# A change to a kernel

A Trainium2 kernel in raw Bass. Each change is traced through the code before it is run; then its result is given, and at the end why.

## The inputs

From the reference program:

~~~python
D_MODEL = 1024
BATCH = 1
SEQ = 1024
DEPTH = 1
DEC_BATCH = 8
DEC_SEQ = 16
PAST_LEN = 512
CHUNK = 64
PLE_DIM = 256
EPS = 1e-6
N_BRANCH = 3
SC_WIDTH = D_MODEL
SC_KERNEL = 3
SSM_INNER = 2 * D_MODEL
SSM_HEAD_DIM = 64
SSM_HEADS = SSM_INNER // SSM_HEAD_DIM
SSM_GROUPS = 4
SSM_STATE = 128
SSM_CONV = 4
SSM_CONV_DIM = SSM_INNER + 2 * SSM_GROUPS * SSM_STATE
CF_WIDTH = D_MODEL
CF_KERNEL = 31
FF_DIM = 2816
FF_KERNEL = 3
OFF_SC = N_BRANCH * D_MODEL
OFF_Z = OFF_SC + 3 * SC_WIDTH
OFF_XBC = OFF_Z + SSM_INNER
OFF_DT = OFF_XBC + SSM_CONV_DIM
OFF_CF = OFF_DT + SSM_HEADS
N_IN = OFF_CF + 2 * CF_WIDTH
kernel_name = "hybrid_streaming_encoder_step"
~~~

The reference program's inputs, by name, type and shape:

~~~text
x_prompt: float32 [1, 1024, 1024]
x_sample: float32 [8, 16, 1024]
p_prompt: float32 [1, 1, 1024, 256]
p_sample: float32 [1, 8, 16, 256]
state_short_conv: float32 [1, 8, 2, 1024]
state_ssm_conv: float32 [1, 8, 3, 3072]
state_ssm: float32 [1, 8, 32, 64, 128]
state_cf_conv: float32 [1, 8, 30, 1024]
state_ffn_conv: float32 [1, 8, 2, 5632]
g_mix: float32 [1, 1024]
w_in: float32 [1, 1024, 13344]
sc_conv_w: float32 [1, 3, 1024]
w_sc_out: float32 [1, 1024, 1024]
ssm_conv_w: float32 [1, 4, 3072]
ssm_conv_b: float32 [1, 3072]
ssm_dt_bias: float32 [1, 32]
ssm_a_log: float32 [1, 32]
ssm_d: float32 [1, 32]
ssm_norm_g: float32 [1, 2048]
w_ssm_out: float32 [1, 2048, 1024]
cf_conv_w: float32 [1, 31, 1024]
cf_conv_b: float32 [1, 1024]
cf_ln_g: float32 [1, 1024]
cf_ln_b: float32 [1, 1024]
w_cf_out: float32 [1, 1024, 1024]
w_o: float32 [1, 1024, 1024]
g_ffn: float32 [1, 1024]
w_up: float32 [1, 1024, 5632]
ff_conv_w: float32 [1, 3, 5632]
ff_conv_b: float32 [1, 5632]
w_down: float32 [1, 2816, 1024]
g_ple: float32 [1, 1024]
w_ple_gate: float32 [1, 1024, 1024]
w_ple_proj: float32 [1, 256, 1024]
g_final: float32 [1024]
~~~

## The kernel

This version passes the check below. Parts that the changes do not touch are left out, as marked.

~~~python
from contextlib import ExitStack, contextmanager
import concourse.bass as bass
from concourse import mybir
F32 = mybir.dt.float32
F32R = mybir.dt.float32r
ALU = mybir.AluOpType
ACT = mybir.ActivationFunctionType
ds = bass.ds
P = 128
D = 1024
TP = 1024
NS, TS = 8, 16
T = TP + NS * TS
NB, BW = 3, T // 3
KD = D // P
HEADS, HD, GROUPS, NST = 32, 64, 4, 128
# ... lines 17 to 39 left out
STEPS = {
    "pool_steps": (("stage_zero", 2), ("eps_done", 1), ("ident_done", 1), ("ones_done", 1), ("v_pads", 1), ("vs_zero", 1), ("pads1", 2), ("ssd_consts", 7), ("pads2", 2)),
    "dve_steps": (("cf_state", 1), ("tables", 1), ("cf_new", 2), ("dt_one_plus", 1), ("dt_done", 2), ("conv_new", 2), ("ssd_region", 1), ("rstd_done", 5), ("ff_new", 1)),
# ... lines 43 to 52 left out
def gemm_phases():
    out = []
    out.append(("cf", 8, "N", [("w_in", 0, 8, OFF_CF + D, P), ("w_in", 0, 8, OFF_CF, P)]))
    out.append(("xbc", 4, "N", [("w_in", 0, 8, OFF_XBC + t * P, 6 * P) for t in range(6)]))
    out.append(("dt", 1, "N", [("w_in", 0, 8, OFF_DT, 0)]))
    sc = []
    for h in range(2):
        for part in (1, 2, 0):
            sc.append(("w_in", 0, 8, OFF_SC + part * D + h * P, 2 * P))
    out.append(("sc", 4, "N", sc))
# ... lines 63 to 65 left out
    out.append(("gate", 4, "N", [("w_in", 0, 8, 2 * D + t * P, 2 * P) for t in range(2)]))
# ... lines 67 to 71 left out
    first = 0
    for p, n in enumerate(FF_PARTS):
        out.append((f"up{p}", n, "N", [("w_up", 0, 8, (first + a * FK) * P, P) for a in range(2)]))
        out.append((f"dn{p}", 4, "M", [("w_down", first, n, t * P, 2 * P) for t in range(2)]))
        first += n
    out.append(("ple", 8, "N", [("w_ple_gate", 0, 8, 0, P), ("w_ple_proj", 0, 2, 0, P)]))
# ... lines 78 to 81 left out
        for step, adds in steps:
# ... lines 83 to 86 left out
def past(name):
    return shared(name)[1]
class Done:
# ... lines 90 to 94 left out
    def wait(self, but=0):
# ... lines 96 to 101 left out
    def loop(self, n, per):
        first = self.n
        with self.eng.Fori(0, n) as i:
            self.i, self.per = i, per
            yield i
            assert self.n - first == per, f"{self.n - first} instructions in an iteration"
        self.i, self.n = None, first + n * per
# ... lines 109 to 117 left out
def build(nc, A, O):
    with ExitStack() as ctx:
# ... lines 120 to 124 left out
        def step(name):
            return S(shared(name)[0])
# ... lines 127 to 139 left out
        w_raw = [take(f"w_raw{s}", KD * P)[0] for s in range(2)]
        w_hi = [take(f"w_hi{s}", KD * P, F32R)[0] for s in range(2)]
# ... lines 142 to 190 left out
        after = [small(f"after{m}", P) for m in range(2)]
# ... lines 192 to 215 left out
        PS = ctx.enter_context(nc.psum_tensor("PS", [P, 8, 512], F32))
# ... lines 217 to 243 left out
        for name, n, operand, body in gemm_phases():
            phases[name] = (n, operand, body, q)
            q += n * len(body)
        n_tiles = q
        def first(name):
            return phases[name][3]
        def body_len(name):
            return len(phases[name][2])
        w_loaded = [S("w_loaded0"), S("w_loaded1")]
        w_hi_done = S("w_hi_done")
# ... lines 254 to 256 left out
        def wait_tile(eng, q):
            eng.wait_ge(tile_done, q + 2)
        def freed(name, t):
            qb = first(name) + t
            return qb % 2, qb // 2 + 2, body_len(name) // 2
# ... lines 262 to 264 left out
        def free(name, t):
            return ps_free[(first(name) + t) % 2]
        def last_free(name, s):
            end = first(name) + phases[name][0] * body_len(name)
            return (end + 1 - s) // 2 + 1
        def slot(name, t):
            return (first(name) + t) % 2
        SIDE_BANK = 5
# ... lines 273 to 295 left out
        def _(sp):
            def load_w(name, t, i):
                n, _, body, qb = phases[name]
                weight, k0, nk, col, step = body[t]
                s = slot(name, t)
                sp.wait_ge(w_lo_done, i * len(body) + qb + t + 1)
                src = W[weight][:, k0:k0 + nk, ds(i * step + col, P)]
                sp.dma_start(w_raw[s][:, 0:nk * P].rearrange("p (k n) -> p k n", k=nk), src).then_inc(w_loaded[s], 16)
            for t in range(2):
                load_w("cf", t, 0)
# ... lines 306 to 323 left out
            def after_loads(name):
                if name == "xbc0":
                    sp.wait_ge(step("cf_new"), past("cf_new") + 2)
                if name[:3] == "xbc" and name != "xbc3":
# ... lines 328 to 335 left out
                if name == "side0":
# ... lines 337 to 345 left out
            for name, (n, operand, body, qb) in phases.items():
# ... lines 347 to 349 left out
                if name == "xbc":
                    for z in range(n):
                        for t in range(len(body)):
                            load_w(name, t, z)
                        after_loads(f"xbc{z}")
                    continue
                with sp.Fori(1 if name == "cf" else 0, n) as i:
                    for t in range(len(body)):
# ... lines 358 to 363 left out
        def _(pe):
            pe.sem_inc(tile_done, 1)
            pe.sem_inc(S("y_ps"), 2)
            def operand_count(name):
                if name in ("ya", "yc", "yb1", "yb2", "wo"):
                    return step(f"{name}_op"), past(f"{name}_op") + 1
                if name in ("up0", "ple"):
# ... lines 371 to 374 left out
            def tile(name, t, i):
                split, before = operand_count(name)
                n, operand, body, qb = phases[name]
                nk = body[t][2]
                s = slot(name, t)
                x_hi, x_lo = (p_hi, p_lo) if body[t][0] == "w_ple_proj" else (n_hi, n_lo) if operand == "N" else (m_hi, m_lo)
                pe.wait_ge(w_lo_done, i * len(body) + qb + t + 3)
                fs, fb, per = freed(name, t)
                pe.wait_ge(ps_free[fs], i * per + fb - 1)
                for k in range(nk):
                    if split is not None and t == 0:
                        pe.wait_ge(split, before + k + 1)
                    w_h, w_l = (x[:, k * P:(k + 1) * P] for x in (w_hi[s], w_lo[s]))
                    for w, x, z in ((w_h, x_hi, 0), (w_h, x_lo, 1), (w_l, x_hi, 2)):
                        for b in range(NB):
                            at_ = k * T + b * BW
                            last = pe.matmul(PS[:, 3 * s + b, 0:BW], w, x[:, at_:at_ + BW],
                                             start=(k == 0 and z == 0), stop=(k == nk - 1 and z == 2))
                last.then_inc(tile_done, 1)
            def side_unit(name, t, i, u):
                _, _, body, qb = phases[name]
                s = slot(name, t)
                if u == 0:
                    pe.wait_ge(w_lo_done, i * 2 + qb + t + 3)
                    fs, fb, per = freed(name, 1 - t)
                    pe.wait_ge(ps_free[fs], i * per + fb - (per if t == 0 else 0))
                else:
                    pe.wait_ge(S("side_out"), i * 4 + (8 if name == "side1" else 0) * 2 + 2 * t + u)
                for k in range(KD):
                    w_h, w_l = (x[:, k * P:(k + 1) * P] for x in (w_hi[s], w_lo[s]))
                    for w, x, z in ((w_h, n_hi, 0), (w_h, n_lo, 1), (w_l, n_hi, 2)):
                        at_ = k * T + u * BW
                        last = pe.matmul(PS[:, SIDE_BANK, 0:BW], w, x[:, at_:at_ + BW],
                                         start=(k == 0 and z == 0), stop=(k == KD - 1 and z == 2))
                last.then_inc(tile_done if u == 2 else S("side_ps"), 1)
            def product(name):
                n, operand, body, qb = phases[name]
# ... lines 412 to 414 left out
                with pe.Fori(0, n) as i:
                    for t in range(len(body)):
                        tile(name, t, i)
            pe.wait_ge(step("ident_done"), past("ident_done") + 1)
            for c in range(9):
# ... lines 420 to 424 left out
                for k in range(KD):
                    last = pe.transpose(PS[:, 4 * b + k // 4, (k % 4) * P:(k % 4 + 1) * P],
                                        x_tok[:, c * D + k * P:c * D + (k + 1) * P], ident[:, :])
                last.then_inc(S("xt_done"), 1)
                pe.wait_ge(S("xn_done"), c + 1)
                for k in range(KD):
                    last = pe.transpose(PS[:, 4 * b + 2 + k // 4, (k % 4) * P:(k % 4 + 1) * P],
                                        xn_tok[b][:, k * P:(k + 1) * P], ident[:, :])
                last.then_inc(S("xnt_done"), 1)
            pe.wait_ge(S("n_ready"), 9)
            pe.wait_ge(S("xt_evac"), 9)
            product("cf")
            product("xbc")
            product("dt")
            product("sc")
            for s in range(2):
                pe.wait_ge(ps_free[s], last_free("sc", s))
            pe.wait_ge(step("ssd_consts"), past("ssd_consts") + 7)
            pe.wait_ge(step("dt_done"), past("dt_done") + 2)
            for m, src in enumerate((dt_t, da_t)):
                for c in range(9):
                    last = pe.transpose(PS[:, m, c * HEADS:(c + 1) * HEADS], src[0:HEADS, c * P:(c + 1) * P],
                                        ident[0:HEADS, 0:HEADS])
            last.then_inc(step("dt_tok_ps"), 1)
            def block_head(sample, c, b):
# ... lines 450 to 453 left out
                for m, w in enumerate((tri[sample], after[sample])):
                    last = pe.matmul(PS[:, 4, m * HEADS:(m + 1) * HEADS], w[:, :], da_cur[:, :], start=True, stop=True)
                last.then_inc(S("acs_ps"), 1)
                for g in range(GROUPS):
                    last = pe.transpose(PS[:, 7, g * P:(g + 1) * P], blk[:, (16 + g) * P:(17 + g) * P], ident[:, :])
                for g in range(GROUPS):
                    last = pe.matmul(PS[:, 6, g * P:(g + 1) * P], blk[:, (16 + g) * P:(17 + g) * P],
                                     blk[:, (20 + g) * P:(21 + g) * P], start=True, stop=True)
                last.then_inc(S("b_ps"), 1)
                for j in range(16):
                    last = pe.transpose(PS[:, j // 4, (j % 4) * P:(j % 4 + 1) * P], blk[:, j * P:(j + 1) * P], ident[:, :])
                last.then_inc(S("x_ps"), 1)
            def cum_rows(sample, g, b0):
                for r in range(HG):
                    h = g * HG + r
                    last = pe.matmul(PS[:, b0 + r // 4, (r % 4) * P:(r % 4 + 1) * P],
                                     da_cur[:, h:h + 1].to_broadcast([P, P]), tri[sample][:, :], start=True, stop=True)
                last.then_inc(S("cum_ps"), 1)
            def prompt_block(i, b):
                c = 2 * i + b
                block_head(0, c, b)
                side_unit("side0", b, i, 0)
# ... lines 476 to 478 left out
                side_unit("side0", b, i, 1)
                for g in range(GROUPS):
# ... lines 481 to 487 left out
                    for r in range(HG):
# ... lines 489 to 491 left out
                        last = pe.matmul(o, h_t[:, h * HD:(h + 1) * HD], ec[g % 2][:, r * P:(r + 1) * P],
                                         start=False, stop=True)
                    last.then_inc(S("y_ps"), 1)
# ... lines 495 to 500 left out
                side_unit("side0", b, i, 2)
# ... lines 502 to 506 left out
            for j in range(16):
                last = pe.transpose(PS[:, j // 4, (j % 4) * P:(j % 4 + 1) * P], h_t[:, j * P:(j + 1) * P], ident[:, :])
            last.then_inc(step("hout_ps"), 1)
# ... lines 510 to 513 left out
            for h in range(HEADS):
                r = h % 2
                last = pe.matmul(PS[64 * r:64 * r + 64, 7, h // 2 * NS:(h // 2 + 1) * NS],
                                 da_cur[:, h:h + 1].to_broadcast([P, HD]), sel[:, :], start=True, stop=True)
            last.then_inc(step("ea_ps"), 1)
            for g in range(GROUPS):
# ... lines 520 to 524 left out
                for u in range(2):
                    side_unit("side1", 0, g, u)
# ... lines 527 to 532 left out
                for r in range(HG):
                    h = g * HG + r
                    o = PS[64 * (r % 2):64 * (r % 2) + 64, 7, (r // 2) * P:(r // 2 + 1) * P]
                    last = pe.matmul(o, xdt[:, h * HD:(h + 1) * HD], lm[0][:, r * P:(r + 1) * P],
                                     start=(r < 2), stop=True, skip_group_check=True)
                for pr in range(4):
                    j = 4 * g + pr
# ... lines 540 to 542 left out
                    for b in range(NS):
                        last = pe.transpose(PS[:, 2 + b // 4, (b % 4) * P:(b % 4 + 1) * P],
                                            s_in[j % 2][:, b * P:(b + 1) * P], ident[:, :])
                    last.then_inc(S("st_ps"), 1)
                    if pr == 0:
# ... lines 548 to 553 left out
                    for z in range(2):
                        last = pe.matmul(PS[:, z, :], xdd[:, j * P:(j + 1) * P], b_msk[:, z * 512:(z + 1) * 512],
                                         start=True, stop=True)
                    last.then_inc(S("sb_ps"), 1)
                    side_unit("side1", (pr + 2) // 3, g, (pr + 2) % 3)
                    pe.wait_ge(S("st_done"), j + 1)
                    for r in range(2):
                        for b in range(NS):
                            o = PS[64 * r:64 * r + 64, 7, pr * P + b * TS:pr * P + (b + 1) * TS]
                            e = (2 * pr + r) * P + b * TS
                            last = pe.matmul(o, s_t[:, b * P + r * HD:b * P + (r + 1) * HD], ec[0][:, e:e + TS],
                                             start=False, stop=True, skip_group_check=True)
                    last.then_inc(S("ys_ps"), 1)
            pe.wait_ge(S("y_done"), 37)
            pe.wait_ge(S("sout_done"), 16)
            for s in range(2):
                pe.wait_ge(ps_free[s], last_free("side1", s))
# ... lines 571 to 587 left out
            product("gate")
# ... lines 589 to 594 left out
            for p, n in enumerate(FF_PARTS):
                product(f"up{p}")
# ... lines 597 to 599 left out
            for c in range(9):
                if c >= 2:
                    pe.wait_ge(S("p_op"), c - 1)
                for k in range(2):
                    last = pe.transpose(PS[:, 6 + c % 2, k * P:(k + 1) * P],
                                        p_tok[:, c * PLE + k * P:c * PLE + (k + 1) * P], ident[:, :])
                last.then_inc(S("p_ps"), 1)
# ... lines 607 to 609 left out
            product("ple")
            pe.wait_ge(S("fin_done"), 9)
            for c in range(9):
# ... lines 613 to 615 left out
                for k in range(KD):
                    last = pe.transpose(PS[:, 2 * b + k // 4, (k % 4) * P:(k % 4 + 1) * P],
                                        h_fin[:, k * T + c * P:k * T + (c + 1) * P], ident[:, :])
                last.then_inc(S("fin_ps"), 1)
        @block.scalar
        def _(act):
            own = Done(act, S("act_own"))
            for s in range(2):
                act.sem_inc(ps_free[s], 1)
# ... lines 625 to 633 stand in the diff
            def store(name, dst, src):
                act.dma_start(dst, src).then_inc(S(name), 16)
            act.dma_start(g_row[:, :], A["g_mix"][0].rearrange("(a n) -> a n", a=1).to_broadcast([P, D]))\
                .then_inc(step("small_in"), 16)
            act.dma_start(dtb[0:HEADS, :], A["ssm_dt_bias"][0].rearrange("(n a) -> n a", a=1)).then_inc(step("small_in"), 16)
            act.dma_start(a_neg[0:HEADS, :], A["ssm_a_log"][0].rearrange("(n a) -> n a", a=1)).then_inc(step("small_in"), 16)
            for r in range(2):
                src = A["ssm_d"][0].rearrange("(a j r) -> a r j", a=1, r=2)[:, r, :]
                act.dma_start(d_col[64 * r:64 * r + 64, :], src.to_broadcast([64, 16]),
                              allow_slow_non_contiguous=True).then_inc(step("small_in"), 16)
            for z, (lo, hi) in enumerate(X_LOADS):
# ... lines 645 to 652 stand in the diff
                own.do(act.activation(x_junk[:, :], x_tok[:, c * D:(c + 1) * D], ACT.Square, accum_out=x_ms[:, c:c + 1]))
                act.activation(x_ms[:, 9 + c:10 + c], x_ms[:, c:c + 1], ACT.Sqrt, bias=eps[:, 0:1], scale=1.0 / D)\
                    .then_inc(S("x_rms"), 1)
            def x_out(c):
                b = c % 2
                act.wait_ge(S("xt_done"), c + 1)
                if c >= 2:
                    act.wait_ge(S(f"xt_store{b}"), 16 * (c // 2))
                act.activation(xt_out[b][:, :], flat(4 * b, 2), ACT.Copy).then_inc(S("xt_evac"), 1)
# ... lines 662 to 664 left out
                act.wait_ge(S("xnt_done"), c + 1)
                act.activation(n_hi[:, :].rearrange("p (k n) -> p k n", k=KD)[:, :, c * P:(c + 1) * P],
                               flat(4 * b + 2, 2).rearrange("p (k n) -> p k n", k=KD), ACT.Copy).then_inc(S("nhi_done"), 1)
            x_square(0)
            x_square(1)
            for c in range(9):
                x_out(c)
                if c + 2 < 9:
                    x_square(c + 2)
# ... lines 674 to 684 stand in the diff
                w = t_cf[:, ds(c * 32 + CK - 1, 1)]
                bias = t_cf[:, ds(c * 32 + CK, 1)]
                act.activation(v_acc[:, 0:TP], cols(v_in, c * CFW + CPAD, TP), ACT.Identity, bias=bias, scale=w)
                act.activation(tail(v_acc[:, TP:T]), seqs(v_in, c * CFW, CPAD), ACT.Identity, bias=bias, scale=w)\
                    .then_inc(S("cf_tap"), 1)
            def cf_out(c):
                act.wait_ge(S("cf_conv"), c + 1)
                store("v_store", chunk(v_d, c), v_acc[:, :])
            act.wait_ge(step("tables"), past("tables") + 1)
# ... lines 694 to 703 stand in the diff
                        act.activation(dst, src, ACT.Copy)
                    act.wait_ge(S(f"xbc_store{t % 2}"), i * 48 + 16 * (t // 2 + 1))
                    act.activation(tile3(wide[:, acc:acc + T]), pset(slot("xbc", t)), ACT.Identity,
                                   scale=t_xbc[:, ds(i * 192 + t * 32 + TC_TAPS + 3, 1)],
                                   bias=t_xbc[:, ds(i * 192 + t * 32 + TC_BIAS, 1)]).then_inc(free("xbc", t), 1)
                    act.wait_ge(S("xbc_conv"), j + 3)
                    act.activation(wide[:, acc:acc + T], wide[:, acc:acc + T], ACT.Silu).then_inc(S("xbc_silu"), 1)
                    act.wait_ge(S("xbc_silu"), j + 1)
# ... lines 712 to 719 stand in the diff
            act.wait_ge(step("cf_new_out"), past("cf_new_out") + 16 * 36)
            own.do(act.activation(row0[0:HEADS, :], dt_t[0:HEADS, :], ACT.Abs))
            own.do(act.activation(row0[0:HEADS, :], row0[0:HEADS, :], ACT.Exp, scale=-1.0))
            act.activation(a_neg[0:HEADS, :], a_neg[0:HEADS, :], ACT.Exp).then_inc(step("dt_exp"), 1)
            act.wait_ge(step("dt_one_plus"), past("dt_one_plus") + 1)
            act.activation(da_t[0:HEADS, :], row1[0:HEADS, :], ACT.Ln).then_inc(step("dt_log"), 1)
# ... lines 726 to 742 stand in the diff
                        w = t_sc[:, ds(i * 64 + h * 32 + TB_TAPS + 2, 1)]
                        act.activation(wide[:, acc:acc + TP], wide[:, wcol(h) + PAD:wcol(h) + PAD + TP],
                                       ACT.Identity, scale=w)
# ... lines 746 to 751 stand in the diff
                        if t == 5:
                            cf_out(i + 4)
            act.wait_ge(S("cf_summed"), 9)
            act.dma_start(vs_d[:, :], v_sum[:, :]).then_inc(step("vs_store"), 16)
            act.wait_ge(S("v_store"), 16 * 9)
            act.wait_ge(S("xbc_store0"), 16 * 13)
            act.wait_ge(S("xbc_store1"), 16 * 13)
            act.wait_ge(step("vs_store"), past("vs_store") + 16)
            act.wait_ge(step("ssd_region"), past("ssd_region") + 1)
# ... lines 761 to 764 left out
                return y_d.rearrange("(k p) n -> p k n", p=P)[:, 4 * g:4 * g + 4, ds(c * P, P)]
            def side_out(name, t, i, u):
                chunks = 8 if name == "side1" else 0
                if u < 2:
                    act.wait_ge(S("side_ps"), i * 4 + 2 * (chunks + t) + u + 1)
                else:
                    wait_tile(act, i * 2 + t + first(name))
                if u == 0:
                    act.wait_ge(S("side_store"), i * 32 + 16 * (chunks + t + 1))
# ... lines 774 to 779 stand in the diff
                act.wait_ge(S("acs_ps"), c + 1)
                act.wait_ge(S("blk_done"), c + 1)
                act.wait_ge(S("acs_done"), c + 1)
                act.activation(dec_col[:, :], PS[:, 4, HEADS:2 * HEADS], ACT.Exp).then_inc(S("dec_done"), 1)
                act.wait_ge(S("b_ps"), c + 1)
                act.activation(b_tok[:, :], PS[:, 7, :], ACT.Copy).then_inc(S("btok_done"), 1)
            def exp_rows(k, par):
                act.wait_ge(S("cum_ps"), k + 1)
                act.wait_ge(S("y_ps"), k + 1)
                act.activation(ec[par][:, :], flat(2 * par, 2), ACT.Exp).then_inc(S("e_done"), 1)
            def exp_diffs(k, par):
                act.wait_ge(S("diff_done"), k + 1)
                act.activation(lm[par][:, :], lm[par][:, :], ACT.Exp).then_inc(S("l_done"), 1)
            load_block(0, 0)
            with act.Fori(0, 4) as i:
                for b in range(2):
                    c = i * 2 + b
                    act.wait_ge(S("blk_done"), c + 1)
# ... lines 798 to 804 stand in the diff
                    for g in range(2):
                        exp_diffs(c * 4 + g, g)
                    side_out("side0", b, i, 1)
                    for g in range(GROUPS):
                        act.wait_ge(S("y_done"), c * 4 + g + 2)
                        store(f"y_store{g % 2}", y_rows(c, g), y_out[g % 2][:, :].rearrange("p (j n) -> p j n", j=4))
                        if g + 2 < GROUPS:
                            exp_rows(c * 4 + g + 2, g % 2)
                            exp_diffs(c * 4 + g + 2, g % 2)
                    side_out("side0", b, i, 2)
            act.wait_ge(step("hout_ps"), past("hout_ps") + 1)
            act.activation(h_out[:, :], flat(0, 4), ACT.Copy).then_inc(step("hout_done"), 1)
# ... lines 817 to 827 left out
            load_state(1)
            ssd_head(8)
            act.wait_ge(step("ea_ps"), past("ea_ps") + 1)
            act.activation(ea_seq[:, :], PS[:, 7, 0:P], ACT.Exp).then_inc(step("ea_done"), 1)
            for g in range(GROUPS):
                k = 32 + g
                act.wait_ge(S("cum_ps"), k + 1)
                if g:
                    act.wait_ge(S("ys_ps"), 4 * g)
# ... lines 837 to 843 stand in the diff
                    side_out("side1", 0, g, u)
                for pr in range(4):
                    j = 4 * g + pr
                    act.wait_ge(S("st_ps"), j + 1)
                    if j:
# ... lines 849 to 856 stand in the diff
                    if j + 2 < 16:
                        load_state(j + 2)
                act.wait_ge(S("y_done"), 34 + g)
                store(f"y_store{g % 2}", y_rows(8, g), y_out[g % 2][:, :].rearrange("p (j n) -> p j n", j=4))
            act.wait_ge(S("y_store0"), 16 * 19)
            act.wait_ge(S("y_store1"), 16 * 19)
            for b in range(2):
                act.wait_ge(S(f"out_ssm_s{b}"), 16 * 8)
            act.wait_ge(S("side_store"), 16 * 17)
            act.dma_start(wide[:, wcol(3):wcol(3) + T], vs_d[:, :]).then_inc(step("vs_in"), 16)
            def stat(dst, n, rstd=True, scale=1.0):
                for b in range(NB):
# ... lines 869 to 873 left out
                    else:
                        act.activation(o, PS[:, 6 + b % 2, 0:BW], ACT.Copy).then_inc(S("stat_out"), 1)
            def wrow(m):
                return wide[:, wcol(m):wcol(m) + T]
            def group_rstd(g):
                act.wait_ge(step("rstd_done"), past("rstd_done") + g + 1)
                store("rg_store", chunk(rg_d, g), wrow(1))
            GROUP_SCALE = float(D) / (INNER // GROUPS)
# ... lines 882 to 897 stand in the diff
                    act.activation(row1[:, :], row0[:, :], ACT.Square).then_inc(S("grp_sq"), 1)
            act.wait_ge(S("rg_store"), 16 * 5)
            act.wait_ge(S("ys_store"), 16 * 17)
            act.wait_ge(S("grp_sum"), 17)
            stat(wrow(3), 4, rstd=False)
            stat(wrow(1), 5, scale=GROUP_SCALE)
            group_rstd(4)
# ... lines 905 to 911 stand in the diff
                    act.dma_start(wrow(0), chunk(yin_d, k)).then_inc(step("ya_in"), 16)
                    act.wait_ge(step("ya_in"), past("ya_in") + k * 16 + 16)
# ... lines 914 to 920 stand in the diff
                    store(f"gate_store{t}", chunk(gate_d, k + 16), rows[t][:, :])
            act.wait_ge(S("var_sum"), 9)
            stat(wrow(1), 6)
            for s in range(2):
                act.wait_ge(S(f"gate_store{s}"), 16 * 5)
            def sum_rows(name, t):
                if name == "ya":
                    return rows[t % 2][:, :], None
                return (row0[:, :], row1[:, :]) if t % 2 == 0 else (cols(wide, wcol(3), T), cols(wide, wcol(0), T))
            done = 0
            for b, name, nxt, op in ((0, "ya", "yc", "ya_op"), (2, "yc", "yb1", "yc_op"),
                                     (1, "yb1", "yb2", "yb1_op"), (1, "yb2", "wo", "yb2_op")):
                ln = body_len(name)
# ... lines 934 to 937 left out
                with act.Fori(0, phases[name][0]) as i:
                    for t in range(ln):
                        k = i * ln + t
# ... lines 941 to 943 left out
                        n_store = i * (16 * ln // 2) + 16 * (t // 2 + done // 2 + 1)
                        act.wait_ge(S(f"acc_store{t % 2}"), 16 * 13 if name == "yb2" else n_store)
                        act.dma_start(gate_row, chunk(gate_d, k + 8 * b)).then_inc(S(f"gate_in{t % 2}"), 16)
                        if name != "ya":
                            act.dma_start(acc_row, chunk(acc_d, k)).then_inc(S(f"acc_in{t % 2}"), 16)
                        if name == "ya":
                            act.wait_ge(step("yc_op"), past("yc_op") + k + 1)
                            act.dma_start(cols(wide, wcol(2), T), chunk(v_d, k)).then_inc(step("yc_in"), 16)
                        elif name in ("yc", "yb1"):
                            half = 0 if name == "yc" else 1
                            act.wait_ge(step(f"{nxt}_op"), past(f"{nxt}_op") + k + 1)
# ... lines 955 to 961 stand in the diff
                            act.wait_ge(step("yc_norm"), past("yc_norm") + k + 1)
                            act.activation(cols(wide, wcol(2), T), cols(wide, wcol(2), T), ACT.Silu,
                                           scale=t_sc[:, ds(k * 32 + TB_LNG, 1)],
                                           bias=t_sc[:, ds(k * 32 + TB_LNB, 1)]).then_inc(S("yc_silu"), 1)
                            act.wait_ge(S("yc_silu"), k + 1)
                            act.activation(cols(n_hi, k * T, T), cols(wide, wcol(2), T), ACT.Copy).then_inc(step("yc_hi"), 1)
                        elif name in ("yc", "yb1"):
# ... lines 969 to 974 stand in the diff
                        else:
                            store(f"acc_store{t % 2}", chunk(acc_d, k), gate_row if name == "ya" else acc_row)
                done += 8
            act.wait_ge(step("wo_op"), past("wo_op") + 9)
            n_res = [0]
            def residual(name, src_d, squares=None):
# ... lines 981 to 989 stand in the diff
                            act.wait_ge(S("sq_sum"), k + squares + 1)
                            act.activation(wide[:, wcol(1):wcol(1) + T], rows[t][:, :], ACT.Square).then_inc(S("sq_done"), 1)
                n_res[0] += 8
            def norm(n_before):
                stat(wrow(0), 7 + n_before // KD)
                for t in range(2):
                    act.wait_ge(S(f"h_store{t}"), 16 * (n_res[0] // 2 + 1))
                for k in range(KD):
# ... lines 998 to 1003 left out
                norm_hi(n_before + KD - 1)
            def norm_hi(m):
                k = m % KD
                act.wait_ge(S("np_scaled"), m + 1)
                act.activation(n_hi[:, k * T:(k + 1) * T], cols(wide, wcol(2 + k % 2), T), ACT.Copy).then_inc(S("np_hi"), 1)
            residual("wo", xt_d, 0)
            norm(0)
            f0 = 0
# ... lines 1012 to 1022 stand in the diff
                        act.wait_ge(S("ff_op"), i + f0 + 1)
                        c0 = (f0 + t * FK) * 32
                        act.activation(tile3(wide[:, wcol(2 + t):wcol(2 + t) + T]), pset(slot(f"up{p}", t)), ACT.Identity,
                                       scale=t_ff[:, ds(i * 32 + c0 + TF_TAPS + 2, 1)],
                                       bias=t_ff[:, ds(i * 32 + c0 + TF_BIAS, 1)]).then_inc(free(f"up{p}", t), 1)
                    act.wait_ge(S("ff_prod"), i + f0 + 1)
                    act.activation(cols(m_hi, i * T, T), cols(wide, wcol(2), T), ACT.Copy).then_inc(S("ff_hi"), 1)
                f0 += n
                if p == 2:
                    for c, src in enumerate(P_TOKENS):
                        act.dma_start(p_tok[:, c * PLE:(c + 1) * PLE], src).then_inc(S("p_in"), 16)
                residual(f"dn{p}", h_d, 9 if p == 2 else None)
            act.dma_start(gf_row[:, :], A["g_final"].rearrange("(a n) -> a n", a=1).to_broadcast([P, D]))\
                .then_inc(step("gf_in"), 16)
            for c in range(9):
                act.wait_ge(S("p_ps"), c + 1)
                act.activation(p_hi[:, :].rearrange("p (k n) -> p k n", k=2)[:, :, c * P:(c + 1) * P],
# ... lines 1040 to 1052 stand in the diff
            for c in range(9):
                act.wait_ge(S("fin_ps"), c + 1)
                act.activation(y_junk[:, :], flat(2 * (c % 2), 2), ACT.Square, accum_out=y_ms[:, c:c + 1]).then_inc(S("y_ms"), 1)
                act.wait_ge(S("y_ms"), c + 1)
                act.activation(y_ms[:, 9 + c:10 + c], y_ms[:, c:c + 1], ACT.Sqrt, bias=eps[:, 0:1], scale=1.0 / D)\
                    .then_inc(S("y_rms"), 1)
                act.wait_ge(S("y_scaled"), c + 1)
                dst = O["y_prompt"][0][c * P:(c + 1) * P, :] if c < 8 else O["y_sample"].rearrange("s t d -> (s t) d")
                act.dma_start(dst, y_tok[c % 2][:, :]).then_inc(S(f"out_y{c % 2}"), 16)
# ... lines 1062 to 1064 left out
        def _(pool):
# ... lines 1066 to 1070 left out
            def lo_next(name, t, i):
                _, _, body, qb = phases[name]
                k = qb + t + 1
                pool.wait_ge(w_hi_done, i * len(body) + k + 1)
                s = k % 2
                pool.tensor_tensor(w_lo[s][:, :], w_raw[s][:, :], w_hi[s][:, :].bitcast(F32), ALU.subtract)\
# ... lines 1077 to 1086 left out
            pool.wait_ge(w_hi_done, 1)
            pool.tensor_tensor(w_lo[0][:, :], w_raw[0][:, :], w_hi[0][:, :].bitcast(F32), ALU.subtract).then_inc(w_lo_done, 1)
# ... lines 1089 to 1094 left out
            with own.loop(8, 3) as i:
                for t in range(2):
                    lo_next("cf", t, i)
# ... lines 1098 to 1112 left out
            with own.loop(4, 12) as i:
                for t in range(6):
                    j = i * 6 + t
                    lo_next("xbc", t, i)
# ... lines 1117 to 1122 left out
                    wait_freed(pool, "xbc", t, i)
                    at_register()
                    own.mark(pool.tensor_copy(rows_, seqs(wide, wcol(t % 2), PAD, PAD - TS, 3)))
                    pool.tensor_copy(cols(t_xbc, j * 32 + TC_PROMPT, 3), wide[:, wcol(t % 2) + TP:wcol(t % 2) + TP + 3])\
                        .then_inc(S("xbc_state"), 1)
                    if t == 5:
                        sum_cf(i)
            lo_next("dt", 0, 0)
            with own.loop(4, 4) as i:
                for t in range(6):
                    h = t // 3
                    j = i * 2 + h
# ... lines 1135 to 1140 stand in the diff
                        pool.sem_inc(S("sc_pads"), 1)
                        wait_freed(pool, "sc", t, i)
                        at_register()
                        own.mark(pool.tensor_copy(rows_, seqs(wide, wcol(h), PAD, 2 - TS, 2)))
                        pool.tensor_copy(cols(t_sc, j * 32 + TB_PROMPT, 2), wide[:, wcol(h) + PAD + TP - 2:wcol(h) + PAD + TP])\
                            .then_inc(S("sc_state"), 1)
                    if t == 5:
                        sum_cf(i + 4)
            for h in range(2):
# ... lines 1150 to 1183 left out
            with pool.Fori(0, 4) as i:
                for b in range(2):
                    c = i * 2 + b
                    decay_x(c)
                    for g in range(GROUPS):
                        decay_c(c * 4 + g, g, g % 2, xbc_blk[b])
                        if g == 1:
                            lo_next("side0", b, i)
            decay_x(8)
            for g in range(GROUPS):
# ... lines 1194 to 1200 left out
                for t in range(2):
                    lo_next("side1", t, g)
# ... lines 1203 to 1218 left out
            with pool.Fori(0, 4) as i:
                for t in range(2):
                    k = i * 2 + t
                    lo_next("gate", t, i)
# ... lines 1223 to 1246 left out
            for p, n in enumerate(FF_PARTS):
                with own.loop(n, 4) as i:
                    for t in range(2):
                        lo_next(f"up{p}", t, i)
# ... lines 1251 to 1256 left out
                        wait_freed(pool, f"up{p}", t, i)
# ... lines 1258 to 1269 left out
            with pool.Fori(0, 7) as i:
                for t in range(2):
                    lo_next("ple", t, i)
            lo_next("ple", 0, 7)
        @block.vector
        def _(v):
# ... lines 1276 to 1319 left out
            with v.Fori(0, 8) as i:
                wait_tile(v, 2 * i + 1)
                v.wait_ge(ps_free[0], i + 2)
                gate = [row0[:, 0:2 * BW].rearrange("p (b n) -> p b n", b=2), row0[:, 2 * BW:TP],
                        row0[:, TP:T].rearrange("p (s n) -> p s n", n=TS)]
                for z, ((src, dst), g_) in enumerate(zip(pieces(1, v_in, i * CFW, CPAD), gate)):
# ... lines 1326 to 1345 left out
            with own.loop(4, 89) as i:
                for t in range(6):
                    j = i * 6 + t
                    wait_freed(v, "xbc", t, i)
# ... lines 1350 to 1369 left out
            v.scalar_tensor_tensor(out=dt_t[h_, :], in0=dt_t[h_, :], scalar=0.0, in1=da_t[h_, :],
                                   op0=ALU.max, op1=ALU.add).then_inc(step("dt_done"), 1)
            v.wait_ge(step("dt_done"), past("dt_done") + 1)
            v.tensor_scalar(da_t[h_, :], dt_t[h_, :], a_neg[h_, 0:1], None, ALU.mult).then_inc(step("dt_done"), 1)
            with own.loop(4, 65) as i:
                for t in range(6):
                    h = t // 3
                    j = i * 2 + h
                    if t % 3 == 1:
                        wait_tile(v, i * 6 + t + first("sc"))
                        wait_freed(v, "sc", t - 1, i)
# ... lines 1381 to 1383 left out
                        for (src, dst), x in zip(pieces(slot("sc", t), wide, wcol(h), PAD), c_):
                            ins = v.tensor_tensor(dst, src, x, ALU.mult)
                        ins.then_inc(free("sc", t), 1)
                    if t % 3 == 2:
# ... lines 1388 to 1392 left out
                        wait_tile(v, i * 6 + t + first("sc"))
                        v.wait_ge(S("sc_conv"), j + 3)
                        acc = tile3(wide[:, wcol(2 + h):wcol(2 + h) + T])
                        v.tensor_tensor(acc, acc, pset(slot("sc", t)), ALU.mult).then_inc(free("sc", t), 1)
# ... lines 1397 to 1432 left out
            def y_tokens(g, blk, bank):
                for pr in range(4):
                    j = 4 * g + pr
                    ins = v.scalar_tensor_tensor(out=y_out[g % 2][:, pr * P:(pr + 1) * P], in0=blk[:, j * P:(j + 1) * P],
                                                 scalar=d_col[:, j:j + 1], in1=PS[:, bank, pr * P:(pr + 1) * P],
# ... lines 1438 to 1483 left out
            for g in range(GROUPS):
# ... lines 1485 to 1491 left out
                for pr in range(4):
                    j = 4 * g + pr
# ... lines 1494 to 1534 left out
            for name, nxt in (("ya", "yc"), ("yc", "yb1"), ("yb1", "yb2"), ("yb2", "wo")):
                n, _, body, _ = phases[name]
                ln = len(body)
                with own.loop(n, ln if name == "ya" else 0) as i:
                    for t in range(ln):
                        k = i * ln + t
# ... lines 1541 to 1558 left out
                        wait_tile(v, k + first(name))
# ... lines 1560 to 1565 left out
                        else:
                            v.wait_ge(S(f"acc_in{t % 2}"), i * (8 * ln) + 16 * (t // 2 + done // 2 - 3))
# ... lines 1568 to 1573 left out
            def residual(name):
                with v.Fori(0, 4) as i:
                    for t in range(2):
                        wait_tile(v, i * 2 + t + first(name))
# ... lines 1578 to 1602 left out
            for p, n in enumerate(FF_PARTS):
                with own.loop(n, 6) as i:
                    for t in range(2):
                        m = i * 2 + 2 * f0 + t
                        c0 = (f0 + t * FK) * 32
                        wait_freed(v, f"up{p}", t, i)
# ... lines 1609 to 1629 left out
            with v.Fori(0, 8) as i:
                wait_tile(v, i * 2 + 1 + first("ple"))
                wait_freed(v, "ple", 0, i)
                v.tensor_tensor(tile3(row1[:, :]), tile3(row1[:, :]), pset(slot("ple", 1)), ALU.mult)\
                    .then_inc(free("ple", 1), 1)
                wait_freed(v, "ple", 1, i)
# ... lines 1636 to 1664 left out
~~~

## The check

Each version is built for the chip and then run in the instruction-level simulator with its race detector on. The run must end, and the outputs must be finite and agree with the reference within bounds. A version can fail by a data race, a semaphore race, a deadlock, NaN or inf, wrong values, a read of memory that it has not written, or a refusal by the build. The simulator fills memory that was never written with NaN and refuses most reads of bytes that still belong to an earlier tile.

## Change 1, to the kernel above

~~~diff
--- before.py
+++ after.py
@@ -625,9 +625,9 @@
             for name in ("v_store", "xbc_store0", "xbc_store1", "yin_store0", "yin_store1", "gate_store0",
                          "gate_store1", "ys_store", "side_store", "rg_store", "y_store0", "y_store1", "acc_store0", "acc_store1", "h_store0", "h_store1"):
                 act.sem_inc(S(name), 16)
-            def split_next(name, t, i):
+            def split_after(name, t, i):
                 n, _, body, qb = phases[name]
-                ln, k = len(body), qb + t + 1
+                ln, k = len(body), qb + t + 2
                 act.wait_ge(tile_done, i * ln + k)
                 act.wait_ge(w_loaded[k % 2], i * (8 * ln) + 16 * (k // 2 + 1))
                 act.activation(w_hi[k % 2][:, :], w_raw[k % 2][:, :], ACT.Copy).then_inc(w_hi_done, 1)
@@ -645,8 +645,9 @@
                 src = A["x_sample"].rearrange("s t d -> (s t) d").unsqueeze(1) if lo == 8 else \
                     A["x_prompt"][0][lo * P:hi * P, :].rearrange("(c p) d -> p c d", p=P)
                 act.dma_start(x_tok[:, lo * D:hi * D].rearrange("p (c d) -> p c d", d=D), src).then_inc(S(f"x_in{z}"), 16)
-            act.wait_ge(w_loaded[0], 16)
-            act.activation(w_hi[0][:, :], w_raw[0][:, :], ACT.Copy).then_inc(w_hi_done, 1)
+            for s in range(2):
+                act.wait_ge(w_loaded[s], 16)
+                act.activation(w_hi[s][:, :], w_raw[s][:, :], ACT.Copy).then_inc(w_hi_done, 1)
             act.wait_ge(step("eps_done"), past("eps_done") + 1)
             def x_square(c):
                 x_arrived(act, c)
@@ -674,11 +675,10 @@
             act.wait_ge(step("cf_state"), past("cf_state") + 1)
             act.wait_ge(S("n_ready"), 9)
             with act.Fori(0, 8) as i:
-                split_next("cf", 0, i)
-                wait_tile(act, 2 * i)
+                split_after("cf", 0, i)
                 act.wait_ge(ps_free[1], i + 1)
                 act.activation(tile3(row0[:, :]), pset(0), ACT.Sigmoid).then_inc(ps_free[0], 1)
-                split_next("cf", 1, i)
+                split_after("cf", 1, i)
             def cf_tap(c):
                 act.wait_ge(S("v_store"), c * 16 + 16)
                 act.wait_ge(S("cf_summed"), c + 1)
@@ -694,10 +694,9 @@
             with act.Fori(0, 4) as i:
                 for t in range(6):
                     j = i * 6 + t
-                    split_next("xbc", t, i)
                     if t == 0:
                         cf_tap(i)
-                    wait_tile(act, j + first("xbc"))
+                    split_after("xbc", t, i)
                     pad, acc = wcol(t % 2), wcol(2 + t % 2)
                     act.wait_ge(S("xbc_state"), j + 1)
                     for src, dst in pieces(slot("xbc", t), wide, pad, PAD):
@@ -712,8 +711,7 @@
                     store(f"xbc_store{t % 2}", chunk(xbc_d, j), wide[:, acc:acc + T])
                     if t == 5:
                         cf_out(i)
-            split_next("dt", 0, 0)
-            wait_tile(act, first("dt"))
+            split_after("dt", 0, 0)
             x_ = tile3(dt_t[0:HEADS, :])
             act.activation(x_, pset(slot("dt", 0), HEADS), ACT.Identity, bias=dtb[0:HEADS, :]).then_inc(free("dt", 0), 1)
             wait_freed(act, "dt", 0, 0)
@@ -726,17 +724,17 @@
             with act.Fori(0, 4) as i:
                 for t in range(6):
                     h = t // 3
-                    split_next("sc", t, i)
                     if t == 0:
                         cf_tap(i + 4)
                     if t % 3 == 0:
-                        wait_tile(act, i * 6 + t + first("sc"))
+                        split_after("sc", t, i)
                         s_, b_, per_ = freed("sc", t + 1)
                         act.wait_ge(ps_free[s_], i * per_ + b_ - per_)
                         if t == 0:
                             act.wait_ge(step("dt_done"), past("dt_done") + 2)
                         act.activation(tile3(rows[h][:, :]), pset(slot("sc", t)), ACT.Copy).then_inc(free("sc", t), 1)
                     elif t % 3 == 1:
+                        split_after("sc", t, i)
                         wait_freed(act, "sc", t, i)
                         acc = wcol(2 + h)
                         act.wait_ge(S(f"yin_store{h}"), i * 16 + 16)
@@ -746,6 +744,7 @@
                         act.activation(tail(wide[:, acc + TP:acc + T]), seqs(wide, wcol(h), PAD), ACT.Identity, scale=w)\
                             .then_inc(S("sc_tap"), 1)
                     else:
+                        split_after("sc", t, i)
                         wait_freed(act, "sc", t, i)
                         acc = wcol(2 + h)
                         store(f"yin_store{h}", chunk(yin_d, i * 2 + h), wide[:, acc:acc + T])
@@ -774,6 +773,7 @@
                 act.activation(side_row[:, u * BW:(u + 1) * BW], PS[:, SIDE_BANK, 0:BW], ACT.Copy)\
                     .then_inc(free(name, t) if u == 2 else S("side_out"), 1)
                 if u == 2:
+                    split_after(name, t, i)
                     wait_freed(act, name, t, i)
                     store("side_store", chunk(gate_d, i * 2 + t + chunks), side_row[:, :])
             def ssd_head(c):
@@ -798,7 +798,6 @@
                     act.wait_ge(S("y_done"), c * 4 + 1)
                     load_block(c + 1, 1 - b)
                     ssd_head(c)
-                    split_next("side0", b, i)
                     side_out("side0", b, i, 0)
                     for g in range(2):
                         exp_rows(c * 4 + g, g)
@@ -837,7 +836,6 @@
                 else:
                     act.wait_ge(S("y_ps"), 34)
                 act.activation(ec[0][:, :], flat(0, 2), ACT.Exp).then_inc(S("e_done"), 1)
-                split_next("side1", 0, g)
                 act.wait_ge(S("diff_done"), k + 1)
                 act.activation(lm[0][:, :], lm[0][:, :], ACT.Exp).then_inc(S("l_done"), 1)
                 for u in range(2):
@@ -849,8 +847,6 @@
                         act.wait_ge(S("ys_ps"), j)
                     act.activation(s_t[:, :], flat(2, 2), ACT.Copy).then_inc(S("st_done"), 1)
                     side_out("side1", (pr + 2) // 3, g, (pr + 2) % 3)
-                    if pr == 0:
-                        split_next("side1", 1, g)
                     act.wait_ge(S("sout_done"), j + 1)
                     act.dma_start(new_states[j], s_out[j % 2][:, :].rearrange("p (b n) -> p b n", b=NS))\
                         .then_inc(S(f"out_ssm_s{j % 2}"), 16)
@@ -882,16 +878,15 @@
             with act.Fori(0, 4) as i:
                 for t in range(4):
                     j = i * 4 + t
-                    split_next("z", t, i)
                     act.wait_ge(S("ys_store"), j * 16 + 16)
                     act.wait_ge(S("grp_sum"), j + 1)
                     act.dma_start(row0[:, :], chunk(y_d, j)).then_inc(S("y_in"), 16)
+                    split_after("z", t, i)
                     if t == 0:
                         act.wait_ge(S("rg_store"), i * 16 + 16)
                         stat(wrow(1), i, scale=GROUP_SCALE)
                     if t == 2:
                         group_rstd(i)
-                    wait_tile(act, j + first("z"))
                     act.activation(tile3(row1[:, :]), pset(slot("z", t)), ACT.Silu).then_inc(free("z", t), 1)
                     act.wait_ge(S("ys_done"), j + 1)
                     store("ys_store", chunk(ys_d, j), row0[:, :])
@@ -905,7 +900,6 @@
             with act.Fori(0, 4) as i:
                 for t in range(2):
                     k = i * 2 + t
-                    split_next("gate", t, i)
                     act.wait_ge(S("var_sum"), k + 1)
                     act.dma_start(wrow(2), chunk(v_d, k)).then_inc(S("v_in_sem"), 16)
                     act.wait_ge(step("ya_op"), past("ya_op") + k + 1)
@@ -914,7 +908,7 @@
                     act.activation(cols(m_hi, k * T, T), wrow(0), ACT.Copy).then_inc(step("ya_hi"), 1)
                     act.wait_ge(S("v_cent"), k + 1)
                     act.activation(wrow(2), wrow(2), ACT.Square).then_inc(S("v_sq"), 1)
-                    wait_tile(act, k + first("gate"))
+                    split_after("gate", t, i)
                     act.wait_ge(S(f"gate_store{t}"), i * 16 + 16)
                     act.activation(tile3(rows[t][:, :]), pset(slot("gate", t)), ACT.Copy).then_inc(free("gate", t), 1)
                     wait_freed(act, "gate", t, i)
@@ -955,7 +949,6 @@
                             act.dma_start(cols(wide, wcol(2), T), chunk(ys_d, k + 8 * half)).then_inc(step(f"{nxt}_in"), 16)
                             if t == 0:
                                 act.dma_start(cols(wide, wcol(1), T), chunk(rg_d, i + 2 * half + 1)).then_inc(step(f"{nxt}_rg"), 16)
-                        split_next(name, t, i)
                         act.wait_ge(S(f"gate_in{t % 2}"), i * (8 * ln) + 16 * (t // 2 + done // 2 + 1))
                         act.activation(gate_row, gate_row, ACT.Sigmoid).then_inc(S("gate_sig"), 1)
                         if name == "ya":
@@ -969,6 +962,7 @@
                             act.wait_ge(step(f"{nxt}_norm"), past(f"{nxt}_norm") + k + 1)
                             hi = m_hi if name == "yc" else n_hi
                             act.activation(cols(hi, k * T, T), cols(wide, wcol(2), T), ACT.Copy).then_inc(step(f"{nxt}_hi"), 1)
+                        split_after(name, t, i)
                         act.wait_ge(S("acc_done"), k + done + 1)
                         if name == "yb2":
                             act.activation(cols(m_hi, k * T, T), acc_row, ACT.Copy).then_inc(step("wo_hi"), 1)
@@ -981,9 +975,9 @@
                 with act.Fori(0, 4) as i:
                     for t in range(2):
                         k = i * 2 + t
-                        split_next(name, t, i)
                         act.wait_ge(S(f"h_store{t}"), i * 16 + 16 * (n_res[0] // 2 + 1))
                         act.dma_start(rows[t][:, :], chunk(src_d, k)).then_inc(S(f"res_in{t}"), 16)
+                        split_after(name, t, i)
                         act.wait_ge(S("res_done"), k + n_res[0] + 1)
                         store(f"h_store{t}", chunk(h_d, k), rows[t][:, :])
                         if squares is not None:
@@ -1012,11 +1006,10 @@
             for p, n in enumerate(FF_PARTS):
                 with act.Fori(0, n) as i:
                     for t in range(2):
-                        split_next(f"up{p}", t, i)
                         if t == 1:
                             act.wait_ge(S("ff_conv"), i * 2 + 2 * f0 + 3)
                             act.activation(cols(wide, wcol(2), T), cols(wide, wcol(2), T), ACT.Silu).then_inc(S("ff_silu"), 1)
-                        wait_tile(act, i * 2 + t + first(f"up{p}"))
+                        split_after(f"up{p}", t, i)
                         act.wait_ge(S("ff_state"), i * 2 + 2 * f0 + t + 1)
                         for src, dst in pieces(slot(f"up{p}", t), wide, wcol(t), PAD):
                             act.activation(dst, src, ACT.Copy)
@@ -1040,13 +1033,15 @@
                                PS[:, 6 + c % 2, 0:2 * P].rearrange("p (k n) -> p k n", k=2), ACT.Copy).then_inc(S("p_hi_done"), 1)
             norm(8)
             def ple(i, last):
-                split_next("ple", 0, i)
                 act.wait_ge(S("fin_done"), i + 1)
                 act.dma_start(row0[:, :], chunk(h_d, i)).then_inc(S("hf_in"), 16)
-                wait_tile(act, i * 2 + first("ple"))
+                if last:
+                    wait_tile(act, i * 2 + first("ple"))
+                else:
+                    split_after("ple", 0, i)
                 act.activation(tile3(row1[:, :]), pset(slot("ple", 0)), ACT.Sigmoid).then_inc(free("ple", 0), 1)
                 if not last:
-                    split_next("ple", 1, i)
+                    split_after("ple", 1, i)
             with act.Fori(0, 7) as i:
                 ple(i, False)
             ple(7, True)
@@ -1135,6 +1130,7 @@
                     lo_next("sc", t, i)
                     if t % 3 == 1:
                         rows_ = cols(t_sc, j * 32 + TB_STATE, 16).rearrange("p (s n) -> p s n", s=NS)
+                        pool.wait_ge(step("dt_done"), past("dt_done") + 2)
                         pool.wait_ge(S("sc_conv"), j + 1)
                         at_register()
                         own.do(pool.tensor_copy(seqs(wide, wcol(h), PAD, 2, 2), rows_))
~~~

### Trace

1. Hunks in order.
- `split_next` becomes `split_after`: k = qb+t+2 instead of qb+t+1. Touches `tile_done`, `w_loaded`, `w_raw`, `w_hi`, `w_hi_done`.
- Start: both slots are split up front.
- cf: `wait_tile` gives way to `split_after` at t=0; at t=1 `split_after` follows the Sigmoid.
- xbc: the split moves behind `cf_tap` and replaces `wait_tile`.
- dt: one call replaces two.
- sc: the split moves into each branch.
- side0/side1: the split moves into `side_out` at u == 2; three older calls go.
- z: the split sits before `stat`/`group_rstd`; `wait_tile` goes.
- gate: the split replaces `wait_tile`.
- ya/yc/yb1/yb2: the split moves to just before `acc_done`.
- residual: behind the `res_in` load. up: in place of `wait_tile`.
- ple: split in iterations 0..6, plain `wait_tile` in the last.
- Pool, sc, t%3 == 1: an added wait on `dt_done`.

2. Slot arithmetic. PE's tile q needs `w_lo_done` q+3, and `wait_tile` is `q + 2`, so `tile_done` starts at 1. At tile q the new call waits for q+2, meaning tile q is done, and fills slot q%2 with tile q+2. That slot's last reader is tile q. The old call at q waited q+1 (tile q-1 done) and filled tile q+1. The protection is the same: tile k is split only after tile k-2 is done. `w_loaded[k % 2]` at 16*(k//2+1) counts the loads of tile k. For ln=6 the step is 48, three loads per slot; for ln=2 it is 16; dt has ln=1 but i=0 only. First trip: cf q=0 gives k=2, `w_loaded[0]` >= 32, correct.

3. Is every tile split exactly once? Tiles 0 and 1 go at the start, then one split per tile. cf has 16 tiles, xbc begins at 16, dt is 40, sc begins at 41, side0 at 65. At dt: k=42, slot 0, `w_loaded[0]` >= 16*22; tile 42 is the 22nd in slot 0, correct. In side1, pr=0 gives (t=0,u=2), pr=3 gives (t=1,u=2): two splits per g. In ple the i=6 calls split local tiles 14 and 15, and `ple(7, True)` splits none. The count closes.

4. Does loading close a cycle? SP's load of tile q+2 waits `w_lo_done` >= q+3, meaning the low part of tile q is done. PE's tile q demands the same value before it starts, so when ACT passes `tile_done` q+2 that condition has already held. What remains is SP's queue order: waits in `after_loads` stand between loads. The printed one, `cf_new`, is a DVE step placed before the conv steps. The rest are left out. The printed chain has no cycle.

5. Does `w_hi_done` still mean "split k done" to Pool? `lo_next` at q waits k+1 = q+2. ACT increments in tile order on a strict FIFO, so q+2 counts tiles 0..q+1. The write to `w_lo[(q+1)%2]` needs tile q-1 done; ACT's split of q+1 waited for that. The read of `w_raw` needs the load, which ACT also waited for. Closed.

6. Do ACT's new wait places stall what a tile needs?
- cf t=1: ACT waits for tile 2i+1. That tile was split one pair earlier, and its PSUM set waits on DVE's previous release, which needs the earlier Sigmoid and that set's earlier tile. No cycle.
- sc: each branch already waited for the tile or its release.
- `side_out` u=2: `wait_tile` precedes, so the added wait is already met, and it stands after the release of the set.
- yb loops: `acc_done` came next and needs the tile anyway. `gate_sig` and (except in yb2, where it follows `acc_done`) the next operand's high half are issued before the split, so DVE is not starved.
- residual: the `res_in` load is issued first; `res_done` needs the tile anyway.
- up t=1: the Silu on `ff_conv` precedes, and `wait_tile` stood at the same place.

7. z is different: tile j is awaited before `stat(wrow(1), i, ...)`, where the older order had `stat` first. If PE issued the group-sum matmuls before `tile("z", 0, i)`, its third chunk would reuse bank 6 (`6 + b % 2`) and could wait for ACT's read, closing a cycle. If it issues them after the tile, nothing closes. PE's z lines are left out, so no fault is established.

8. Which orders did the later split give Pool for free? The old `lo_next` at q implied that ACT had entered tile q; now it implies only that ACT passed the split at q-1. At sc t=1, i=0: the old increment came after t=0's `act.wait_ge(step("dt_done"), past("dt_done") + 2)`; the new one comes at t=0's split, before that wait. Pool's pad writes to `wide[wcol(0)]` need DVE's xbc work finished, and `sc_conv` j+1 = 1 appears to be met from the start. The added `pool.wait_ge(step("dt_done"), past("dt_done") + 2)` restores exactly the lost edge. It cannot hang: dt_done follows ACT's Ln and the dt tile, neither of which needs Pool's sc t=1 pads. At later iterations it is already met.

9. The same question at xbc t=0: tile 17 is now split at cf's last tile, before ACT's wait on `tables`. Pool handles state rows of `t_xbc` next. Whether Pool waits for the tables itself lies in omitted lines, so this stays open without a shown failure.

10. The same at up0: its tile 1 is now split at wo's last tile, before `norm(0)` uses `wrow(0)`. Pool's FF pads go to `wide`. PE's `up0` operand has its own count, and `norm_hi` signals `np_hi` for a consumer. If that consumer is Pool, ahead of its FF loop, the pads follow all eight scalings. The consumer's lines are omitted. For up1 and later, plain residuals use `rows`, not the pads.

11. Does PE running earlier hurt PSUM or operands? A tile still waits for `ps_free` of tile q-2. Before the SSD, PE waits for `last_free("sc", s)`; after it, for `last_free("side1", s)`. Operands for ya..wo have counts in `operand_count`. ACT writes `n_hi` in ya only after passing all eight gate tiles, and `m_hi` in yc after ya's `acc_done`. Bank 5 is protected by `side_out` and `freed(name, 1 - t)`. Nothing printed loosens these.

12. DVE: in cf it still waits for `ps_free[0]` i+2, which is the Sigmoid; in sc for ACT's release of t-1; in xbc and up for `wait_freed`. These are explicit and do not rely on the weight chain.

13. No new buffer or operand type appears; `w_hi[1]` is written from `w_raw[1]` after `w_loaded[1]` reaches 16, by the same legal Copy.

14. Forecast: slot reuse, load counts and tail all close, and the one edge visibly lost by running ahead is restored by the added `dt_done` wait. The riskiest new access is Pool's early sc pad write, closed by that line. The remaining risks are the wait order in z (a hang) and Pool's early reads at xbc (a race), neither shown by printed lines. A pass is the likelier result.

Verdict before the run: it passes the check (chance of passing: 64 in 100).

### Result

The version passed the check.

## Why change 1 passed

A near version failed with a data race:

~~~text
RaceCondition: Single-core race (core 0)
WRITE(wide_63) without proper synchronization with prior op READ(wide_63) which is DVE instruction #450, but this WRITE is only synchronized with DVE instructions through #445.
Prior Instruction I-11824 : DVE TensorScalarPtr wait:S[act_steps]>=2 out=[dt.float32@da_t_78_set:[[1152, 32], [1, 1152]]] in=[dt.float32@wide_63_set+3:[[4724, 32], [1, 1152]], 0, dt.float32@da_t_78_set:[[1152, 32], [1, 1152]]] op0=AluOpType.is_equal reverse0=False op1=AluOpType.add reverse1=False apply_transpose=False is_tensor_scalar_addr=False is_scalar_tensor_tensor=True is_tensor_tensor_scan=False negate_second_output=False  update:S[dve_own]++1
[cut]
~~~

From that version to this one:

~~~diff
--- before.py
+++ after.py
@@ -1131,4 +1131,5 @@
                     if t % 3 == 1:
                         rows_ = cols(t_sc, j * 32 + TB_STATE, 16).rearrange("p (s n) -> p s n", s=NS)
+                        pool.wait_ge(step("dt_done"), past("dt_done") + 2)
                         pool.wait_ge(S("sc_conv"), j + 1)
                         at_register()
~~~

The early split moves an order that Pool had been borrowing. In the kernel before the change, `w_hi_done` reached 44, the value `lo_next("sc", 1, 0)` awaits, only at `split_next("sc", 1, 0)`. That call stood behind ACT's t=0 wait `act.wait_ge(step("dt_done"), past("dt_done") + 2)`, which protected Pool's pad write. Now `split_after("sc", 0, 0)` supplies the 44th split (tile 43) before that wait, so the weight chain no longer says that DVE's dt work is finished.

The near version lacks only the added `pool.wait_ge(step("dt_done"), past("dt_done") + 2)`. There a WRITE of `wide_63` is ordered through DVE #445, but not after DVE #450, which reads it: a TensorScalarPtr on 32 partitions into `da_t`, waiting on `act_steps`. The message is cut before it names the writer; likely it is the `tensor_copy` into `seqs(wide, wcol(h), PAD, 2, 2)`.

With the line, the pad write follows both `dt_done` increments. The first comes from the `scalar_tensor_tensor` that takes `da_t`, computed from the result of #450, as `in1`; the second is issued only after `v.wait_ge(step("dt_done"), past("dt_done") + 1)`. The rule comes from the code and the message: a write must be ordered after every earlier read of its bytes.

On a chip. No chip run of this version is shown, and a pass in the simulator leaves that open.

The trace in hindsight. Step 8 decided it: it found that Pool's order came from where ACT's split stood, and that the added `dt_done` wait replaces it. One statement there names only earlier work, not the read that was left open: "Pool's pad writes to `wide[wcol(0)]` need DVE's xbc work finished". The access left open in the near version is DVE's dt read of `wide` into `da_t`.

The counts in steps 2, 3 and 5 recompute correctly, including tile 42 at 16*22. Step 8's "appears to be met from the start" for `sc_conv` was a guess. Steps 4, 7, 9 and 10 rested partly on left-out lines; the pass settles their doubts about z, the xbc tables and the up0 pads for the simulator.

To carry over. When a producer's increment is moved earlier to run ahead, list what its consumer was ordered behind only through the increment's old position, and check that each such order, here the `dt_done` edge before Pool's `wide` write, has a wait of its own.
